# Startup adaLN stream: which shift/scale column groups give a K quarter to VectorE, and where those loads are issued among the TensorE pieces

A Trainium2 kernel in Tile, reviewed for correctness before it was run.

## The reference

~~~python
import jax, jax.numpy as jnp
from jax import lax
import numpy as np
D_MODEL = 2048
BATCH = 1
SEQ = 256
DEPTH = 2
CTX_LEN = 256
GRID_W = 64
D_MIX = D_MODEL
HEAD_DIM = 128
ATTN_W = D_MIX // 2
N_HEADS = ATTN_W // HEAD_DIM
N_KV_HEADS = 2
GQA_GROUP = N_HEADS // N_KV_HEADS
KV_W = N_KV_HEADS * HEAD_DIM
POOL_W = D_MIX // 4
POOL_WINDOWS = (2, 4, 8, 16)
POOL_GROUPS = len(POOL_WINDOWS)
POOL_GC = POOL_W // POOL_GROUPS
FOURIER_W = D_MIX - ATTN_W - POOL_W
FOURIER_GROUPS = 4
FOURIER_GC = FOURIER_W // FOURIER_GROUPS
OFF_Q = 0
OFF_K = OFF_Q + ATTN_W
OFF_V = OFF_K + KV_W
OFF_POOL = OFF_V + KV_W
OFF_FOURIER = OFF_POOL + POOL_W
OFF_GATE = OFF_FOURIER + FOURIER_W
IN_W = OFF_GATE + D_MIX
Q_BLOCK = 128
ROPE_THETA = 10000.0
AXIS_ROT = HEAD_DIM // 2
EPS = 1e-6
kernel_name = "hybrid_gqa_pool_fourier_prefix_dit"
def rmsnorm(x, g):
    xf = x.astype(jnp.float32)
    y = xf * lax.rsqrt(jnp.mean(xf * xf, axis=-1, keepdims=True) + EPS)
    return (y * g.astype(jnp.float32)).astype(x.dtype)
def axial_rope_tables(n):
    rows_count = n // GRID_W
    row = jnp.broadcast_to(jnp.arange(rows_count, dtype=jnp.float32)[:, None], (rows_count, GRID_W)).reshape(-1)
    col = jnp.broadcast_to(jnp.arange(GRID_W, dtype=jnp.float32)[None, :], (rows_count, GRID_W)).reshape(-1)
    inv = ROPE_THETA ** (-jnp.arange(0, AXIS_ROT, 2, dtype=jnp.float32) / AXIS_ROT)
    ang = jnp.stack([row[:, None] * inv, col[:, None] * inv], axis=1)
    return jnp.cos(ang), jnp.sin(ang)
def apply_axial_rope(x, cos, sin):
    B, N, H, _ = x.shape
    xr = x.astype(jnp.float32).reshape(B, N, H, 2, 2, AXIS_ROT // 2)
    x1, x2 = xr[..., 0, :], xr[..., 1, :]
    c = cos[None, :, None]
    s = sin[None, :, None]
    out = jnp.stack([x1 * c - x2 * s, x2 * c + x1 * s], axis=-2)
    return out.reshape(B, N, H, HEAD_DIM).astype(x.dtype)
def attend(qg, keys, vals):
    s = jnp.einsum('bqkgd,bskd->bkgqs', qg, keys, preferred_element_type=jnp.float32) * (HEAD_DIM ** -0.5)
    p = jax.nn.softmax(s, axis=-1).astype(vals.dtype)
    return jnp.einsum('bkgqs,bskd->bqkgd', p, vals)
def latent_attention(q, k, v, kc, vc):
    B, N = q.shape[:2]
    keys = jnp.concatenate([kc, k], axis=1)
    vals = jnp.concatenate([vc, v], axis=1)
    nb = N // Q_BLOCK
    qb = q.reshape(B, nb, Q_BLOCK, N_KV_HEADS, GQA_GROUP, HEAD_DIM).transpose(1, 0, 2, 3, 4, 5)
    o = lax.map(lambda qi: attend(qi, keys, vals), qb)
    return o.transpose(1, 0, 2, 3, 4, 5).reshape(B, N, ATTN_W)
def context_attention(qc, kc, vc):
    B, C = qc.shape[:2]
    qg = qc.reshape(B, C, N_KV_HEADS, GQA_GROUP, HEAD_DIM)
    return attend(qg, kc, vc).reshape(B, C, ATTN_W)
def multiscale_pool(u, pool_w, pool_scale):
    B, N, _ = u.shape
    uf = u.astype(jnp.float32).reshape(B, N, POOL_GROUPS, POOL_GC)
    cs = jnp.concatenate([jnp.zeros((B, 1, POOL_GROUPS, POOL_GC), jnp.float32), jnp.cumsum(uf, axis=1)], axis=1)
    t = jnp.arange(N, dtype=jnp.int32)
    outs = []
    for gi, win in enumerate(POOL_WINDOWS):
        lo = jnp.clip(t - win // 2, 0, N - 1)
        hi = jnp.clip(t + (win - win // 2) - 1, 0, N - 1)
        cnt = (hi - lo + 1).astype(jnp.float32)
        csg = cs[:, :, gi]
        win_sum = jnp.take(csg, hi + 1, axis=1) - jnp.take(csg, lo, axis=1)
        outs.append(win_sum / cnt[None, :, None] - uf[:, :, gi])
    pooled = jnp.stack(outs, axis=2).astype(u.dtype)
    y = jnp.einsum('bngc,gcd->bngd', pooled, pool_w).reshape(B, N, POOL_W)
    return y * pool_scale
def fourier_mix(u, fourier_w):
    B, N, _ = u.shape
    uf = u.astype(jnp.float32).reshape(B, N, FOURIER_GROUPS, FOURIER_GC)
    f = jnp.fft.fft2(uf, axes=(1, 3), norm='ortho').real.astype(u.dtype)
    return jnp.einsum('bngc,gcd->bngd', f, fourier_w).reshape(B, N, FOURIER_W)
def split_proj(p):
    return (p[..., OFF_Q:OFF_K], p[..., OFF_K:OFF_V], p[..., OFF_V:OFF_POOL],
            p[..., OFF_POOL:OFF_FOURIER], p[..., OFF_FOURIER:OFF_GATE], p[..., OFF_GATE:])
def merge_branches(att, u_pool, u_four, g, pool_w, pool_scale, fourier_w, w_out):
    mixed = jnp.concatenate([att, multiscale_pool(u_pool, pool_w, pool_scale), fourier_mix(u_four, fourier_w)], axis=-1)
    return (mixed * jax.nn.silu(g)) @ w_out
def setup_inputs(seed: int = 0) -> dict:
    key = jax.random.key(seed)
    ks = jax.random.split(key, 20)
    f32 = jnp.float32
    nrm = lambda k, shape: jax.random.normal(k, shape, f32)
    return {
        "x": nrm(ks[0], (BATCH, SEQ, D_MODEL)),
        "c": nrm(ks[1], (BATCH, D_MODEL)),
        "ctx": nrm(ks[2], (BATCH, CTX_LEN, D_MODEL)),
        "c_ctx": nrm(ks[3], (D_MODEL,)),
        "ada_w": nrm(ks[4], (DEPTH, D_MODEL, 3 * D_MODEL)) * (0.5 * D_MODEL ** -0.5),
        "ada_b": nrm(ks[5], (DEPTH, 3 * D_MODEL)) * 0.01,
        "norm_g": 1.0 + 0.02 * nrm(ks[6], (DEPTH, D_MODEL)),
        "w_in": nrm(ks[7], (DEPTH, D_MODEL, IN_W)) * (D_MODEL ** -0.5),
        "q_norm_g": 1.0 + 0.02 * nrm(ks[8], (DEPTH, HEAD_DIM)),
        "k_norm_g": 1.0 + 0.02 * nrm(ks[9], (DEPTH, HEAD_DIM)),
        "pool_w": nrm(ks[10], (DEPTH, POOL_GROUPS, POOL_GC, POOL_GC)) * (POOL_GC ** -0.5),
        "pool_scale": 1.0 + 0.02 * nrm(ks[11], (DEPTH, POOL_W)),
        "fourier_w": nrm(ks[12], (DEPTH, FOURIER_GROUPS, FOURIER_GC, FOURIER_GC)) * (FOURIER_GC ** -0.5),
        "w_out": nrm(ks[13], (DEPTH, D_MIX, D_MODEL)) * (D_MIX ** -0.5),
        "final_norm_g": 1.0 + 0.02 * nrm(ks[14], (D_MODEL,)),
    }
def reference(x, c, ctx, c_ctx, ada_w, ada_b, norm_g, w_in, q_norm_g, k_norm_g,
              pool_w, pool_scale, fourier_w, w_out, final_norm_g):
    B, N, _ = x.shape
    C = ctx.shape[1]
    cos, sin = axial_rope_tables(N)
    xc = ctx
    for l in range(DEPTH):
        last = l == DEPTH - 1
        shift, scale, gate = jnp.split(jax.nn.silu(c) @ ada_w[l] + ada_b[l], 3, axis=-1)
        shift_c, scale_c, gate_c = jnp.split(jax.nn.silu(c_ctx) @ ada_w[l] + ada_b[l], 3, axis=-1)
        h = rmsnorm(x, norm_g[l]) * (1.0 + scale[:, None]) + shift[:, None]
        hc = rmsnorm(xc, norm_g[l]) * (1.0 + scale_c) + shift_c
        if last:
            pkv = hc @ w_in[l][:, OFF_K:OFF_POOL]
            kc, vc = pkv[..., :KV_W], pkv[..., KV_W:]
        else:
            qc, kc, vc, upc, ufc, gc = split_proj(hc @ w_in[l])
        kc = rmsnorm(kc.reshape(B, C, N_KV_HEADS, HEAD_DIM), k_norm_g[l])
        vc = vc.reshape(B, C, N_KV_HEADS, HEAD_DIM)
        q, k, v, up, uf, g = split_proj(h @ w_in[l])
        q = apply_axial_rope(rmsnorm(q.reshape(B, N, N_HEADS, HEAD_DIM), q_norm_g[l]), cos, sin)
        k = apply_axial_rope(rmsnorm(k.reshape(B, N, N_KV_HEADS, HEAD_DIM), k_norm_g[l]), cos, sin)
        v = v.reshape(B, N, N_KV_HEADS, HEAD_DIM)
        att = latent_attention(q, k, v, kc, vc)
        out = merge_branches(att, up, uf, g, pool_w[l], pool_scale[l], fourier_w[l], w_out[l])
        x_new = x + gate[:, None] * out
        if not last:
            qc = rmsnorm(qc.reshape(B, C, N_HEADS, HEAD_DIM), q_norm_g[l])
            attc = context_attention(qc, kc, vc)
            outc = merge_branches(attc, upc, ufc, gc, pool_w[l], pool_scale[l], fourier_w[l], w_out[l])
            xc = xc + gate_c * outc
        x = x_new
    return rmsnorm(x, final_norm_g)
_drawn_inputs = setup_inputs
def setup_inputs(seed=0):
    import zlib
    import numpy as np
    out = dict(_drawn_inputs(seed))
    spreads = {}
    factors = {'ctx': 5.366,
     'ada_b': 8.0,
     'norm_g': 8.0,
     'q_norm_g': 8.0,
     'k_norm_g': 8.0,
     'pool_scale': 8.0,
     'final_norm_g': 2.787}
    for name, (base, spread) in spreads.items():
        noise = np.random.default_rng([zlib.crc32(name.encode()), seed]).standard_normal(out[name].shape)
        drawn = base * np.exp(spread * noise) if base else spread * noise
        out[name] = __import__('jax').numpy.asarray(drawn.astype(out[name].dtype))
    for name, factor in factors.items():
        out[name] = (out[name] * factor).astype(out[name].dtype)
    return out
~~~

## The kernel before

This version deadlocked:

~~~text
DeadlockException: Deadlock detected!
Tile gpart_152 (needed by I-431, InstTensorCopy from kernel.py::831) is waiting for a slot of tag 'A0' of pool 'ap' (bufs=1); all of that tag's slots are held by x0_0_85.
Tile sm_69_341 (needed by I-434, InstMatmult from kernel.py::840) is waiting for a slot of tag 'sm' of pool 'sm' (bufs=4); all of that tag's slots are held by sm_25_148, sm_26_149, sm_27_150, sm_79_385.
Tile whi_102_506 (needed by I-508, InstTensorCopy from kernel.py::120) is waiting for a slot of tag 'whi' of pool 'wp' (bufs=3); all of that tag's slots are held by whi_73_346, whi_84_420, whi_87_437.
Tile a0_108_553 (needed by I-554, InstDMACopy from kernel.py::878) is waiting for a slot of tag 'a0' of pool 'st' (bufs=4); all of that tag's slots are held by a0_104_523, a0_89_447, a0_95_487, a0_96_493.
Tile raw_119_645 (needed by I-646, InstDMACopy from kernel.py::126) is waiting for a slot of tag 'raw' of pool 'wp' (bufs=3); all of that tag's slots are held by raw_101_504, raw_105_544, raw_110_586.
If the tiles on a line above must be live at the same time, raise bufs= for their tag or give some of them another tag.
  line 1058, in kernel: with tile.TileContext(nc) as tc:
~~~

Parts that the change does not touch are left out, as marked.

~~~python
import math
from contextlib import ExitStack
import numpy as np
import concourse.bacc as bacc
import concourse.bass as bass
import concourse.tile as tile
from concourse import mybir
from concourse._compat import with_exitstack
from concourse.bass_utils import run_bass_kernel_spmd
F32 = mybir.dt.float32
F32R = mybir.dt.float32r
I32 = mybir.dt.int32
BF16 = mybir.dt.bfloat16
AF = mybir.ActivationFunctionType
ALU = mybir.AluOpType
AX = mybir.AxisListType
P = 128
D = 2048
KT = D // P
N = 256
C = 256
T = N + C
NH = 8
EPS = 1e-6
WINDOWS = (2, 4, 8, 16)
AHEAD = 400
ST = 4
KS = 4
ND = (0, 0, 0, 0, 0, 1, 1, 1, 1, 1)
KG = 2
NE = 3
DLOW = -60
LAG_K = 13.0
PFK, QK, Q0 = 2, 1, 1
RATE = 14
LOOK = 42
LATE = 40
WIDE = 3
TJ = 2
T2 = 11
LEAD = 3
LAG_S, LAG_T, LAG_E, LAG_Q = 4.3, 1.4, 5.6, 0.0
GROUPS = (1, 1, 2, 2, 2, 2, 2, 2, 1, 1)
LOW = -400
CHAIN = 200
PRE = 6
FILL = ((1.69, 1.5, 0.55, 1.43, 1.0), (0.04, 1.61, 0.01, 0.66, 0))
VB, VG, VF, VS, VC, VW = 0, 96, 128, 144, 152, 184
@with_exitstack
def backbone(
    ctx: ExitStack,
    tc: tile.TileContext,
    xT: bass.AP,
    vec: bass.AP,
    ada0: bass.AP,
    adar: bass.AP,
    wb: bass.AP,
    wg: bass.AP,
    wo: bass.AP,
    wot: bass.AP,
    fgr: bass.AP,
    wgs: bass.AP,
    gqk: bass.AP,
    pw: bass.AP,
    fw: bass.AP,
    rope: bass.AP,
    band: bass.AP,
    icnt: bass.AP,
    dft0: bass.AP,
    cc: bass.AP,
    ident: bass.AP,
    out: bass.AP,
):
    nc = tc.nc
    V, S, G, PE = nc.vector, nc.scalar, nc.gpsimd, nc.tensor
    const = ctx.enter_context(tc.tile_pool(name="const", bufs=1))
    hp = ctx.enter_context(tc.tile_pool(name="hp", bufs=1))
    ap_ = ctx.enter_context(tc.tile_pool(name="ap", bufs=1))
    wp = ctx.enter_context(tc.tile_pool(name="wp", bufs=3))
    t2p = ctx.enter_context(tc.tile_pool(name="t2p", bufs=T2))
    sp = ctx.enter_context(tc.tile_pool(name="sp", bufs=4))
    mm = ctx.enter_context(tc.tile_pool(name="mm", bufs=4, space=bass.MemoryType.PSUM))
    sm = ctx.enter_context(tc.tile_pool(name="sm", bufs=4, space=bass.MemoryType.PSUM))
    late = {"f4": ctx.enter_context(tc.tile_pool(name="f4p", bufs=4))}
    count = [0]
    def name(s):
        count[0] += 1
        return f"{s}_{count[0]}"
    def t2(s, shape=(P, 512), dt=F32):
        return t2p.tile(list(shape), dt, tag="t2", name=name(s))
    def mmt():
        return mm.tile([P, 512], F32, tag="mm", name=name("mm"))
    def smt():
        return sm.tile([P, 512], F32, tag="sm", name=name("sm"))
    vt = const.tile([P, VW], F32, name="vt")
    nc.sync.dma_start(vt, vec)
    abq = const.tile([P, 2, 2, KT, 2], F32, name="abq")
    xk = [ap_.tile([P, 4, T], F32, tag=f"A{g}", name=f"x0_{g}") for g in range(4)]
    def load_x(g, n):
        for j in range(0, 4, n):
            nc.sync.dma_start(xk[g][:, j : j + n], xT[:, 4 * g + j : 4 * g + j + n])
    idt = const.tile([P, P], F32, name="idt")
    ones = const.tile([P, P], F32, name="ones")
    V.memset(ones, 1.0)
    epst = const.tile([P, 1], F32, name="epst")
    V.memset(epst, EPS)
    acc = const.tile([P, 64, 2, 2], F32, name="acc")
    V.memset(acc, 0.0)
    ab = [const.tile([P, 2, KT, 2], F32, name=f"ab{l}") for l in range(2)]
    gate = [const.tile([P, KT, 2], F32, name=f"gate{l}") for l in range(2)]
    adab = vt[:, VB : VB + 96]
    ng = vt[:, VG : VG + 32]
    fg = vt[:, VF : VF + 16]
    psc = vt[:, VS : VS + 8]
    def silu(dst, src, tmp):
        S.activation(tmp, src, AF.Tanh, scale=0.5)
        V.tensor_scalar(tmp, tmp, 1.0, 0.5, op0=ALU.add, op1=ALU.mult)
        V.tensor_mul(dst, tmp, src)
    def split(src, hi, lo):
        i = S.copy(hi, src)
        V.tensor_sub(lo, src, hi.bitcast(F32))
        return i
    def wpiece(ap, shape):
        with tc.high_priority(offset=ahead[0]):
            raw = wp.tile(list(shape), F32, tag="raw", name=name("raw"))
            nc.sync.dma_start(raw, ap)
            hi = wp.tile(list(shape), F32R, tag="whi", name=name("whi"))
            lo = wp.tile(list(shape), F32R, tag="wlo", name=name("wlo"))
            pace[0] = split(raw, hi, lo)
        return hi, lo
    pace = [None]
    ahead = [0]
    def store_cb(cvk, tp):
        PE.transpose(tp, cvk, idt)
        crow = t2("crow", (32, P))
        S.copy(crow, tp)
        dp = ctx.enter_context(tc.tile_pool(name="dp", bufs=1, space=bass.MemoryType.DRAM))
        cd = dp.tile([32, P], F32, name="cd")
        late["store"] = lambda: nc.sync.dma_start(cd, crow)
        late["cd"] = cd.rearrange("(v k) p -> v (k p)", v=2)
        late["gd"] = dp.tile([KT, P], F32, name="gd")
    def ada_units():
        rp = late["rp"]
        cbt = None
        segs = (
            [(u, 0) for u in range(16)],
            [(u, 1) for u in range(48)],
            [(u, 0) for u in range(16, 64)],
            [(u, 1) for u in range(48, 64)],
        )
        for seg in segs:
            h = seg[0][1]
            with tc.high_priority(offset=LOW):
                cbt = rp.tile([P, 2, 1024], F32, tag="cbt", bufs=1, name=name("cbt"))
                for v in range(2 if seg[0][0] < 48 else 1):
                    nc.sync.dma_start(cbt[:, v], late["cd"][v, 1024 * h : 1024 * h + 1024].partition_broadcast(P))
            for u, _ in seg:
                with tc.high_priority(offset=LOW):
                    raw = rp.tile([P, 1024], F32, tag="araw", bufs=3, name=name("araw"))
                    d = nc.sync.dma_start(raw, adar[u, h])
                    tc.add_manual_dep(
                        d.ins, pace[0].ins.name, mybir.DependencyInfo(mybir.DependencyClass.Sync, mybir.DependencyReason.DATA)
                    )
                    for v in range(2 if u < 48 else 1):
                        junk = rp.tile([P, 1024], BF16, tag="ajunk", bufs=1, name=name("ajunk"))
# ... lines 166 to 172 left out
    def fill(n=1):
        owed[0] += n
        while owed[0] >= 1 and done[0] < 128:
            owed[0] -= 1
            if next(ada, None) is not None:
                done[0] += 1
    def fill_to(n):
# ... lines 180 to 193 left out
    def rsqrt_small(ss, n, final):
        v = sp.tile([P, n], F32, tag="nv", name=name("nv"))
        V.tensor_scalar(v, ss, 1.0 / P, EPS, op0=ALU.mult, op1=ALU.add)
        y = sp.tile([P, n], F32, tag="ny", name=name("ny"))
        t = sp.tile([P, n], F32, tag="nt", name=name("nt"))
# ... lines 199 to 207 left out
    class H:
        def __init__(self, nt, tag, rot=0):
            self.both = [hp.tile([P, 2, nt], F32R, tag=f"h{(k + rot) % KT}", name=name(tag)) for k in range(KT)]
# ... lines 211 to 224 left out
    class Side:
        def __init__(self):
            self.q, self.t = [], 0.0
        def add(self, key, gen, delay, after=None):
            self.q.append([key, gen, self.t + delay, after])
        def step(self, e):
            try:
# ... lines 232 to 236 left out
        def tick(self, dt):
            self.t += dt
            for e in self.q[:WIDE]:
                if e[2] <= self.t and not any(o[0] == e[3] for o in self.q):
                    self.step(e)
                    return
# ... lines 243 to 245 left out
    side = Side()
    def b_piece(h, accs, kk, hi, lo, ks=0):
        for tt, a in enumerate(accs):
            c = slice(tt * P, tt * P + P)
            for j in range(2):
                k = 2 * kk + j
                mm3(a, h.hi[k][:, c], h.lo[k][:, c], hi[:, j], lo[:, j], k == ks, k == KT - 1)
                side.tick(0.64)
    def b_chunk(l, ch, h, ntt, nfill, ks=0):
        accs = [mmt() for _ in range(ntt)]
        for kk in range(ks // 2, 8):
            hi, lo = wpiece(wb[l, ch, kk], (P, 2, 512))
            b_piece(h, accs, kk, hi, lo, ks)
            fill(nfill)
        return accs
# ... lines 261 to 283 left out
    def pair8(n, rest):
        q8 = late["q8"]
        if n == 4:
            return [q8.tile([P, n, *rest], F32R, tag="q8", name=name("q8")) for _ in range(2)]
        t = q8.tile([P, 2, n, *rest], F32R, tag="q8", name=name("q8"))
# ... lines 289 to 293 left out
    def pool_branch(l, u, mixed, off, nst):
# ... lines 295 to 305 left out
        for g in range(4):
            z = smt()
            for s in range(nst):
                for mt in range(2):
                    for i in range(2):
                        PE.matmul(
                            z[:, s * N : s * N + N], u[i][:, 2 * s + mt, g * P : g * P + P], br[g][:, mt],
                            start=mt == 0 and i == 0, stop=mt == 1 and i == 1,
                        )
            zs = t2("z", (P, nt))
# ... lines 316 to 322 left out
    def f4(s, shape, dt=F32R):
        return late["f4"].tile(list(shape), dt, tag="f4", name=name(s))
# ... lines 325 to 330 left out
    def pool_tables(l):
# ... lines 332 to 336 left out
        for g in range(4):
            bt = t2("band", (P, 2, N))
            nc.sync.dma_start(bt, band[g])
            if g % 2 == 0:
                b2 = f4("bandr", (P, 2, 2, N))
            br.append(b2[:, g % 2])
            S.copy(br[g], bt)
        tabs.update(p=(pwt, it, br))
    def fourier_tables(l):
# ... lines 346 to 348 left out
        dr = wp.tile([P, 2, N], F32, tag="raw", name=name("dft"))
# ... lines 350 to 395 left out
    def rope_tables(l):
# ... lines 397 to 400 left out
        gc = const.tile([P, 2, P], F32, tag="gc", name=name("gc"))
        V.tensor_copy(gc, gt[:, 0:4:2])
        tb_ = []
        for w in range(2):
            tb = const.tile([P, 2, 2, P], F32, tag=f"tab{w}", name=name("tab"))
            for i in range(2):
                V.tensor_mul(tb[:, i], rt[:, i], gt[:, 2 * w + i].unsqueeze(1).to_broadcast([P, 2, P]))
            tb_.append(tb)
        tabs.update(gc=gc, tb=tb_)
    tabs = {}
    def head_rstd(raws, nh, final):
        ss = sp.tile([P, len(raws), nh], F32, tag="ss", name=name("ss"))
        for i, (tt, r) in enumerate(raws):
            sq = t2("sq", (P, nh, P))
            S.activation(sq, r.rearrange("p (h d) -> p h d", d=P), AF.Square)
            V.tensor_reduce(ss[:, i], sq, axis=AX.X, op=ALU.add)
        return rsqrt_small(ss.rearrange("p a b -> p (a b)"), len(raws) * nh, final)
    def rope_one(tt, r, nh, w):
        gc, tb = tabs["gc"], tabs["tb"][w]
# ... lines 420 to 434 left out
    def evac_raw(accs):
        res = []
        with tc.high_priority(offset=AHEAD):
            for tt, a in enumerate(accs):
                r = t2("raw")
                S.copy(r, a)
                res.append((tt, r))
        return res
    def k_prep(kraw, kT):
# ... lines 444 to 456 left out
    def q_prep(qraw, qT, rq):
        rq.append(head_rstd(qraw, 4, P ** -0.5))
        for tt, r in qraw:
            qo = rope_one(tt, r, 4, 0)
# ... lines 461 to 467 left out
    def attention(g, qt, qT, rq, kT, vv, mixed, off):
        rq = rq[0]
        kts = range(4) if qt < 2 else range(2, 4)
        k0, nk = kts[0] * P, len(kts) * P
        c = slice(qt * P, qt * P + P)
        ck = slice(k0, k0 + nk)
        cg = slice(g * P, g * P + P)
        ps = []
        nm = sp.tile([P, 3, 4], F32, tag="nm", name=name("nm"))
        for h in range(4):
# ... lines 478 to 487 left out
            S.activation(p[:, :nk], p[:, :nk], AF.Copy, scale=nm[:, 2, h : h + 1])
            ps.append(p)
            yield 0.64 * nk / T, LAG_S if h == 3 else LAG_Q
        o = smt()
        prev = None
        def pv(i, kt, ph, pl):
            mm3(o, vv[0][:, kt, cg], vv[1][:, kt, cg], ph, pl, i == 0, i == len(kts) - 1)
        for i, kt in enumerate(kts):
            tp = smt()
# ... lines 497 to 510 left out
    def layer(l, h, xs, chunk0):
# ... lines 512 to 520 left out
        for g in (2, 3) if l == 0 else ():
            mixed[g] = ap_.tile([P, 4, T], F32, tag=f"A{g}", name=name("mix"))
# ... lines 523 to 545 left out
        if l == 0:
            mixed[1] = ap_.tile([P, 4, T], F32, tag="A1", name=name("mix"))
# ... lines 548 to 555 left out
        with tc.high_priority(offset=AHEAD):
            for tt, a in enumerate(accs):
                r = t2("kraw", (P, 256))
                S.copy(r, a[:, 0:256])
                kraw.append((tt, r))
                split(a[:, 256:512], vv[0][:, tt], vv[1][:, tt])
        side.add("k", k_prep(kraw, kT), 0.0)
        if l == 0:
# ... lines 564 to 570 left out
            mixed[0] = ap_.tile([P, 4, T], F32, tag="A0", name=name("mix"))
# ... lines 572 to 584 left out
        for m in korder:
            if m not in eg:
                th = gate_evac(a_tile(wg[l, m], h, list(range(KT)), nt, FILL[l][3]), nt)
                if m < 8:
# ... lines 589 to 593 left out
        if l == 0:
            xs = [None] * 4
            for g in (2, 3, 0, 1):
                xs[g] = ap_.tile([P, 4, T], F32, tag=f"A{g}", name=name("x1"))
# ... lines 598 to 603 left out
        rstd = const.tile([P, nt], F32, tag="rstd", name=name("rstd"))
        def finish(k, a, ss_):
# ... lines 606 to 612 left out
            if k == 1:
                dum = sp.tile([P, 1], F32, tag="dum", name=name("dum"))
# ... lines 615 to 631 left out
        for s in range(2):
            a = mmt()
            c = slice(s * N, s * N + N)
            for half, (hi, lo) in enumerate(ws):
                for j in range(8):
                    kk = korder[half * 8 + j]
                    mm3(a[:, :N], hi[:, j], lo[:, j], m.hi[kk][:, c], m.lo[kk][:, c], half + j == 0, half * 8 + j == 15)
                    if s == 1 and half == 0 and j == TJ:
                        late["between"](xs, rstd, total)
            total = finish(k, a, (s,))
# ... lines 642 to 647 left out
    def out_tok(xs, m, korder):
        q8, rp = late["q8"], late["rp"]
        res = [q8.tile([P, D], F32, tag="q8", name=name("res")) for _ in range(2)]
        grow = rp.tile([P, D], F32, tag="cbt", bufs=1, name="grow")
        frow = [rp.tile([P, 1024], F32, tag="araw", bufs=3, name=name("frow")) for _ in range(2)]
# ... lines 653 to 655 left out
        gc = sp.tile([P, KT], F32, tag="gcol", bufs=1, name="gcol")
# ... lines 657 to 662 left out
        dum = sp.tile([P, 1], F32, tag="dum", name=name("dum"))
# ... lines 664 to 673 left out
        rt = [sp.tile([P, 2], F32, tag=f"rt{tt}", bufs=1, name=f"rt{tt}") for tt in range(2)]
        ss = [sp.tile([P, 4], F32, tag=f"ssq{tt}", bufs=1, name=f"ssq{tt}") for tt in range(2)]
        def rows(a, tt, kk, hi, lo):
            c = slice(tt * P, tt * P + P)
            for j in range(2):
                k = korder[2 * kk + j]
                mm3(a, m.hi[k][:, c], m.lo[k][:, c], hi[:, j], lo[:, j], 2 * kk + j == 0, 2 * kk + j == KT - 1)
                side.tick(0.64)
        def evac(a, ch, tt):
# ... lines 683 to 711 left out
        for ch in range(3):
            accs = [mmt() for _ in range(2)]
            for kk in range(8):
                hi, lo = wpiece(wot[ch, kk], (P, 2, 512))
                for tt in range(2):
                    rows(accs[tt], tt, kk, hi, lo)
            if ch == 0:
                side.finish("turn")
# ... lines 720 to 723 left out
        for i in range(8 + LEAD):
            if i < 8:
                if i % 5 < 2:
                    with tc.high_priority(offset=ahead[0]):
                        raw = wp.tile([P, 2, 512], F32, tag="raw", name=name("raw"))
                        nc.sync.dma_start(raw, wot[3, i])
                        hi, lo = f4("whi", (P, 2, 512)), f4("wlo", (P, 2, 512))
                        split(raw, hi, lo)
                    ws.append((hi, lo))
                else:
                    ws.append(wpiece(wot[3, i], (P, 2, 512)))
                rows(accs[0], 0, i, *ws[i])
            if i == 7:
                evac(accs[0], 3, 0)
            if i >= LEAD:
                rows(accs[1], 1, i - LEAD, *ws[i - LEAD])
        evac(accs[1], 3, 1)
    def gate_evac(a, nt):
        with tc.high_priority(offset=AHEAD):
            th = t2("th", (P, nt))
            g = a[:, :nt]
            if nt == N:
                g = t2("gs", (P, N))
                S.copy(g, a[:, N:])
                V.tensor_add(g, g, a[:, :N])
            S.activation(th, g, AF.Tanh, scale=0.5)
            V.scalar_tensor_tensor(th, th, 1.0, g, op0=ALU.add, op1=ALU.mult)
        return th
    for g in range(4):
        load_x(g, 2 if g < 3 else 1)
    cq = [f4("cq", (P, 2, 512), F32) for _ in range(2)]
    h0 = H(T, "h")
    def startup():
        st = tc.tile_pool(name="st", bufs=ST)
        with st as st:
            cs = st.tile([P, KT, 32], F32, tag="cs", bufs=1, name="cs")
            V.memset(cs, 0.0)
            ctmp = st.tile([P, 2 * KT], F32, tag="ctmp", bufs=1, name="ctmp")
            cv = vt[:, VC : VC + 2 * KT]
            S.activation(ctmp, cv, AF.Tanh, scale=0.5)
            dum = sp.tile([P, 1], F32, tag="dum", name="dum0")
            root = S.activation(dum, ctmp[:, 0:1], AF.Sqrt, bias=epst, scale=0.0)
            V.tensor_scalar(ctmp, ctmp, 1.0, 0.5, op0=ALU.add, op1=ALU.mult)
            V.tensor_mul(cs[:, :, 0:2], ctmp.rearrange("p (k v) -> p k v", v=2), cv.rearrange("p (k v) -> p k v", v=2))
            cvk = st.tile([P, 2, KT], F32, tag="cvk", bufs=1, name="cvk")
            V.tensor_copy(cvk, cs[:, :, 0:2].rearrange("p k v -> p v k"))
            rstd = const.tile([P, T], F32, tag="rstd", name="rstd0")
            ss = [smt(), mmt()]
            def stats(g):
                q = [t2("sq") for _ in range(4)]
                for j in range(4):
                    x = xk[g][:, j]
                    if j == 3:
                        V.tensor_mul(q[j], x, x)
                    else:
                        i = S.activation(q[j], x, AF.Square)
                        if g == 0 and j == 0:
                            tc.add_manual_dep(
                                i.ins, root.ins.name, mybir.DependencyInfo(mybir.DependencyClass.NoSync, mybir.DependencyReason.DATA)
                            )
                    if j % 2:
                        V.tensor_add(q[j - 1], q[j - 1], q[j])
                pairs = [(o, c, j) for o, c in zip(ss, halves) for j in (0, 2)]
                for o, c, j in pairs if g == 3 else sorted(pairs, key=lambda e: e[2]):
                    PE.matmul(o[:, :N], ones, q[j][:, c], start=g == 0 and j == 0, stop=g == 3 and j == 2)
            halves = [slice(v * N, v * N + N) for v in range(2)]
            def norm():
                stats(3)
                for o, c in zip(ss, halves):
                    S.activation(rstd[:, c], o[:, :N], AF.Sqrt, bias=epst, scale=1.0 / D)
                for c in halves:
                    V.reciprocal(rstd[:, c], rstd[:, c])
                V.tensor_scalar(adab[:, KT : 2 * KT], adab[:, KT : 2 * KT], 1.0, None, op0=ALU.add)
            first = [mmt() for _ in range(4)]
            early = {}
            gfirst = [smt() for _ in range(NE)]
            accs = []
            part = ap_.tile([P, 4, T], F32, tag="A1", name="part")
            gpart = ap_.tile([P, 4, T], F32, tag="A0", name="gpart")
            backlog, jobs = [], []
            def rows(ready, ch, bs, k, i, b, s0, s1):
                for t, a in enumerate(bs):
                    c = slice(t * P, t * P + P)
                    for n_, (x_, w_) in enumerate(((h0.hi[k], b[0]), (h0.hi[k], b[1]), (h0.lo[k], b[0]))):
                        backlog.append((ready, a, x_[:, c], w_[:, i], s0 and n_ == 0, s1 and n_ == 2))
            def pick(ap, w, k0, n):
                return wpiece(ap[k0 // 2, :, k0 % 2 : k0 % 2 + n], (P, n, w))
            def main(ready, ch, k0, n):
                if ch == 0 and k0 == 0:
                    accs.extend(mmt() for _ in range(4))
                b = pick(wb[0, ch], 512, k0, n)
                for i in range(n):
                    k = k0 + i
                    rows(ready, ch, accs if ch == 0 else first, k, i, b, k == 0, k == (KT if ch == 0 else KS) - 1)
            def gates(ready, w, k0, n):
                if w == 1 and k0 == 0:
                    early.update({8 + i: smt() for i in range(NE)})
                e = pick(wgs[w], NE * P, k0, n)
                for i in range(n):
                    k = k0 + i
                    for t in range(NE):
                        c = slice(t * P, t * P + P)
                        o = early[8 + t] if w else gfirst[t]
                        for n_, (x_, w_) in enumerate(((h0.hi[k], e[0]), (h0.lo[k], e[0]), (h0.hi[k], e[1]))):
                            backlog.append((ready, o, w_[:, i, c], x_, k == 0 and n_ == 0, k == (KT if w else KG) - 1 and n_ == 2))
            def save(dst, src):
                for t, a in enumerate(src):
                    S.copy(dst[:, t], a)
            def work(n):
                while n > 0 and (backlog or jobs):
                    while jobs and len(backlog) < LOOK:
                        f, *a = jobs.pop(0)
                        f(*a)
                    if not backlog or backlog[0][0] > now[0]:
                        return
                    _, o, lt, r, s0, s1 = backlog.pop(0)
                    PE.matmul(o, lt, r, start=s0, stop=s1)
                    if s1 and o is first[-1]:
                        save(part, first)
                    if s1 and o is gfirst[-1]:
                        save(gpart, gfirst)
                    n -= 1
            now = [0]
            def queue(ready, k0, gs):
                for f, kl in ((main, KS), (gates, KG)):
                    jobs.append((f, ready, (k0 < kl) == (f is main), k0, gs))
                for f, kl in ((main, KS), (gates, KG)):
                    if k0 + gs == kl:
                        for k in range(0, kl, 2):
                            jobs.append((f, ready, f is gates, k, 2))
            k0 = 0
            start = [sum(GROUPS[:j]) * P * 4096 for j in range(len(GROUPS))]
            def dvec(j):
                gs, k0, n = GROUPS[j], sum(GROUPS[:j]), P * GROUPS[j] * 1024
                for e in range(ND[j]):
                    if ND[j - 1] < ND[j] and not used[e]:
                        used[e] = True
                        for v in range(2):
                            nc.sync.dma_start(cq[e][:, v], late["cd"][v, 1536 - 512 * e : 2048 - 512 * e].partition_broadcast(P))
                    raw = st.tile([P, 2 * gs, 512], F32, tag="a0", name=name("a0"))
                    pi = start[j] + (3 - e) * n
                    nc.sync.dma_start(raw, ada0[pi : pi + n].rearrange("(p b r) -> p b r", b=2 * gs, r=512))
                    with tc.high_priority(offset=DLOW):
                        for q in range(2 * gs):
                            for v in range(2):
                                V.scalar_tensor_tensor(
                                    t2("junk") if v == 0 else raw[:, q], raw[:, q], 1.0, cq[e][:, v], op0=ALU.mult, op1=ALU.mult,
                                    accum_out=abq[:, e, q // gs, k0 + q % gs, v : v + 1],
                                )
            used = [False, False]
            def piece(j, kk):
                n, w_ = P * GROUPS[j] * 1024, 256 * GROUPS[j]
                raw = st.tile([P, 4, w_], F32, tag="a0", name=name("a0"))
                pi = start[j] + kk * n
                nc.sync.dma_start(raw, ada0[pi : pi + n].rearrange("(p k n) -> p k n", k=4, n=w_))
                return raw
            def ada_part(a, raw, kk, first_, last, w_):
                for i in range(4):
                    PE.matmul(
                        a[32 * i : 32 * i + 32, :w_], cs[:, 4 * kk + i], raw[:, i], start=first_, stop=last, tile_position=(0, 32 * i)
                    )
            def warm(n):
                for _ in range(n):
                    PE.matmul(first[3][:, :P], ones, ones, start=True, stop=True)
            with tc.manual_schedule(engines={mybir.EngineType.PE}):
                warm(10)
                for g in range(3):
                    stats(g)
                norm()
                for j, gs in enumerate(GROUPS):
                    a = smt()
                    w_ = 256 * gs
                    npc = 4 - ND[j]
                    raws = []
                    for kk in range(npc):
                        if j == 1 and kk == 3:
                            late["store"]()
                        if kk == npc - 1 and j + 1 < len(GROUPS):
                            dvec(j + 1)
                        raws.append(piece(j, kk))
                        now[0] = 4 * j + kk + 4 - npc
                        if kk + 4 - npc == (PFK if j else 3):
                            queue(4 * j + 4 + (QK if j else Q0), k0, gs)
                        if j == 0 and kk == 3:
                            nc.sync.dma_start(idt, ident)
                        ada_part(a, raws[kk], kk, kk == 0, kk == npc - 1, w_)
                        if j == 0 and kk < 3:
                            warm(2)
                        if j == 1 and kk < 2:
                            warm(3 - 2 * kk)
                        work(RATE * gs // 2)
                    with tc.high_priority(offset=CHAIN if j == 0 else 0):
                        ev = t2("ev")
                        S.copy(ev[:, :w_], a[:, :w_])
                        if j:
                            work(4)
                        else:
                            warm(3)
                        for q in range(2 * gs):
                            PE.transpose(a[:, q * P : q * P + P], ev[:, q * P : q * P + P], idt)
                        if j:
                            work(4)
                        else:
                            store_cb(cvk, a[:32, 2 * P : 3 * P])
                            warm(2)
                        red = sp.tile([P, 2, gs, 2], F32, tag="red", name=name("red"))
                        V.tensor_reduce(
                            red.rearrange("p w k v -> p (w k) v"), a[:, :w_].rearrange("p (q g r) -> p q r g", g=4, r=32)[:, :, 0:2, :],
                            axis=AX.X, op=ALU.add,
                        )
                        dst = ab[0][:, :, k0 : k0 + gs]
                        bias = adab[:, : 2 * KT].rearrange("p (w k) -> p w k", w=2)[:, :, k0 : k0 + gs]
                        for e in range(ND[j]):
                            V.tensor_add(red, red, abq[:, e, :, k0 : k0 + gs])
                        V.tensor_add(dst, red, bias.unsqueeze(3).to_broadcast([P, 2, gs, 2]))
                        V.tensor_mul(dst[:, 1], dst[:, 1], ng[:, k0 : k0 + gs].unsqueeze(2).to_broadcast([P, gs, 2]))
                        for i in range(gs):
                            k = k0 + i
                            for vs in ((0,), (1,)) if k == 0 else ((0, 1),):
                                make_h(h0, k, xk[k // 4][:, k % 4], rstd, 0, vs)
                    k0 += gs
                now[0] = 10 ** 6
                work(LATE)
                pool_tables(0)
                fourier_loads(0)
                work(10 ** 6)
                rope_tables(0)
        late["q8"] = ctx.enter_context(tc.tile_pool(name="q8p", bufs=2))
        late["rp"] = ctx.enter_context(tc.tile_pool(name="rp", bufs=2))
        fill(PRE)
        return accs, early, part, gpart
    def between(xs, rstd, total):
        fill_to(96)
        ada_cols(ab[1][:, 0], 16, 48)
        ada_cols(ab[1][:, 1], 32, 64)
        scale_cols(ab[1][:, 1], 1)
        late["h1"] = h1 = H(T, "h")
        total()
        for k in range(KT):
            make_h(h1, k, xs[k // 4][:, k % 4], rstd, 1, (0,))
    late["between"] = between
    xs, rstd = layer(0, h0, None, startup)
    h1 = late["h1"]
    x1, rstd1 = xs, rstd
    def make_ctx():
        for k in (8, 9, 10, 11, 12, 13, 14, 15, 0, 1, 2, 3, 4, 5, 6, 7):
            make_h(h1, k, x1[k // 4][:, k % 4], rstd1, 1, (1,))
            if k in (11, 15):
                yield
    late["make_ctx"] = make_ctx
    layer(1, h1, xs, lambda: (b_chunk(1, 0, h1, 2, 0), {}, None, None))
def _order():
    h = N // 2
    return np.concatenate([np.arange(h + 1), N - np.arange(1, h)])
def _tables():
    f8 = np.float64
    t = _order()
    band = np.zeros((4, P, 2, N), np.float32)
    icnt = np.zeros((P, 4, N), np.float32)
    for gi, win in enumerate(WINDOWS):
        lo = np.clip(t - win // 2, 0, N - 1)
        hi = np.clip(t + (win - win // 2) - 1, 0, N - 1)
        cnt = hi - lo + 1
        m = ((t[:, None] >= lo[None]) & (t[:, None] <= hi[None])).astype(np.float32)
        m[np.arange(N), np.arange(N)] -= cnt
        band[gi] = m.reshape(2, P, N).transpose(1, 0, 2)
        icnt[:, gi] = (1.0 / cnt)[None]
    ang = 2 * np.pi * (np.outer(t, t) % N) / N
    d = np.concatenate([np.cos(ang), np.sin(ang)], 1).astype(np.float32)
    dft = d.reshape(2, P, 512).transpose(1, 0, 2)
    dft0 = np.concatenate([dft[:, :, : N // 2 + 1], dft[:, :, N + 1 : N + N // 2]], 2)
    e = np.arange(P)
    an = 2 * np.pi * (np.outer(e, e) % P) / P
    cc = np.stack([np.cos(an), -np.sin(an)], 1).astype(np.float32)
    f4 = np.float32
    inv = (f4(10000.0) ** (-np.arange(0, 64, 2, dtype=f4) / f4(64))).astype(f4)
    row = (t // 64).astype(f4)
    col = (t % 64).astype(f4)
    ag = np.stack([row[:, None] * inv, col[:, None] * inv], 1).astype(f8)
    c4 = np.stack([np.cos(ag), np.cos(ag)], 2).reshape(N, P)
    s4 = np.stack([-np.sin(ag), np.sin(ag)], 2).reshape(N, P)
    rope = np.stack([c4, s4]).astype(f4).reshape(2, 2, P, P).transpose(2, 0, 1, 3)
    return dict(rope=rope, band=band, icnt=icnt, dft0=dft0, cc=cc, ident=np.eye(P, dtype=f4))
def _layout(x, c, ctx, c_ctx, ada_w, ada_b, norm_g, w_in, q_norm_g, k_norm_g, pool_w, pool_scale, fourier_w, w_out, final_norm_g):
    x, c, ctx, c_ctx, ada_w, ada_b, norm_g, w_in, q_norm_g, k_norm_g, pool_w, pool_scale, fourier_w, w_out, final_norm_g = (
        np.asarray(a) for a in (x, c, ctx, c_ctx, ada_w, ada_b, norm_g, w_in, q_norm_g, k_norm_g, pool_w, pool_scale, fourier_w, w_out, final_norm_g)
    )
    def cols(a):
        return a.reshape(-1, P).T
    t = {}
    t["xT"] = np.concatenate([x[0][_order()], ctx[0][_order()]], 0).T.reshape(KT, P, T).transpose(1, 0, 2)
    cv = np.stack([c[0], c_ctx], 0)
    t["vec"] = np.concatenate(
        [cols(ada_b), cols(norm_g), cols(final_norm_g), cols(pool_scale), cv.reshape(2, KT, P).transpose(2, 1, 0).reshape(P, 2 * KT)], 1
    )
    ps, k0 = [], 0
    for gs, nd in zip(GROUPS, ND):
        c = slice(k0 * P, (k0 + gs) * P)
        a0 = np.concatenate([ada_w[0, :, :D][:, c], ada_w[0, :, D : 2 * D][:, c]], 1)
        for q in range(4):
            w = a0[512 * q : 512 * q + 512]
            ps.append((w.reshape(512, 2 * gs, P).transpose(2, 1, 0) if q >= 4 - nd else w.reshape(4, P, 256 * gs).transpose(1, 0, 2)).reshape(-1))
        k0 += gs
    t["ada0"] = np.concatenate(ps, 0)
    ar = np.concatenate([ada_w[0, :, 2 * D :], ada_w[1]], 1)
    t["adar"] = ar.reshape(2, 1024, 64, P).transpose(2, 0, 3, 1)
    wb = np.concatenate([w_in[:, :, 1536:2560], w_in[:, :, 1024:1536], w_in[:, :, 0:1024]], 2)
    t["wb"] = wb.reshape(2, 8, 2, P, 5, 512).transpose(0, 4, 1, 3, 2, 5)
    t["wg"] = w_in[:, :, 2560:].reshape(2, 2, 8, P, KT, P).transpose(0, 4, 1, 3, 2, 5)
    t["wgs"] = np.stack([w_in[0, :, o : o + 384].reshape(8, 2, P, 384).transpose(0, 2, 1, 3) for o in (3968, 3584)])
# ... lines 1034 to 1045 left out
_NAMES = ["xT", "vec", "ada0", "adar", "wb", "wg", "wo", "wot", "fgr", "wgs", "gqk", "pw", "fw", "rope", "band", "icnt", "dft0", "cc", "ident"]
def _result(y):
    return np.ascontiguousarray(y.reshape(N, D)[np.argsort(_order())]).reshape(1, N, D)
def kernel(**inputs):
# ... lines 1050 to 1052 left out
    for n in _NAMES:
        a = arrays[n]
        feeds[f"in_{n}"] = a
        args[n] = nc.dram_tensor(f"in_{n}", a.shape, mybir.dt.from_np(a.dtype), kind="ExternalInput").ap()
    args["out"] = nc.dram_tensor("out_0", (2, P, D), F32, kind="ExternalOutput").ap()
# ... lines 1058 to 1062 left out
~~~

## The change

The startup streams the first layer's shift and scale weights in ten column groups of four K quarters, while TensorE fills its gaps with early projection and gate matmuls. The change hands the last quarter to VectorE from the third group on rather than the sixth, so each such group costs TensorE three pieces instead of four. For groups 2 to 4 the VectorE load is issued right after the group's own first piece. Later groups keep their one-group prefetch, and each TensorE piece is now requested ahead of the VectorE load.

~~~diff
--- before.py
+++ after.py
@@ -25,9 +25,9 @@
 WINDOWS = (2, 4, 8, 16)
 AHEAD = 400
 ST = 4
 KS = 4
-ND = (0, 0, 0, 0, 0, 1, 1, 1, 1, 1)
+ND = (0, 0, 1, 1, 1, 1, 1, 1, 1, 1)
 KG = 2
 NE = 3
 DLOW = -60
 LAG_K = 13.0
@@ -855,9 +855,9 @@
             start = [sum(GROUPS[:j]) * P * 4096 for j in range(len(GROUPS))]
             def dvec(j):
                 gs, k0, n = GROUPS[j], sum(GROUPS[:j]), P * GROUPS[j] * 1024
                 for e in range(ND[j]):
-                    if ND[j - 1] < ND[j] and not used[e]:
+                    if not used[e]:
                         used[e] = True
                         for v in range(2):
                             nc.sync.dma_start(cq[e][:, v], late["cd"][v, 1536 - 512 * e : 2048 - 512 * e].partition_broadcast(P))
                     raw = st.tile([P, 2 * gs, 512], F32, tag="a0", name=name("a0"))
@@ -895,13 +895,15 @@
                     w_ = 256 * gs
                     npc = 4 - ND[j]
                     raws = []
                     for kk in range(npc):
+                        raws.append(piece(j, kk))
                         if j == 1 and kk == 3:
                             late["store"]()
-                        if kk == npc - 1 and j + 1 < len(GROUPS):
+                        if kk == 0 and ND[j] and j < 5:
+                            dvec(j)
+                        if kk == npc - 1 and 5 <= j + 1 < len(GROUPS):
                             dvec(j + 1)
-                        raws.append(piece(j, kk))
                         now[0] = 4 * j + kk + 4 - npc
                         if kk + 4 - npc == (PFK if j else 3):
                             queue(4 * j + 4 + (QK if j else Q0), k0, gs)
                         if j == 0 and kk == 3:
~~~

## The check

The check is the build for the chip, then a run in the instruction-level simulator with its race detector on. The run must end, and the outputs must be finite and agree with the reference within bounds. The ways it can end:

A. it passes
B. a data race: two accesses to the same memory (SBUF, PSUM or DRAM) that nothing orders, a PSUM bank conflict among them
C. a semaphore race: a wait that different increments can meet, or an increment or clear that is not ordered with a wait and can change what the wait sees
D. deadlock or hang: instructions wait on each other for ever, whether the build finds the cycle, the simulator stops, or the run times out
E. NaN or inf turns up in an output or on the way
F. wrong values: finite, but they differ from the reference by more than the check allows
G. a read of memory that was never written or still holds another tile's data, or an access out of bounds
H. the build refuses the kernel: no space, an operand or instruction that the hardware rules do not allow, or a check of the builder such as low-precision accumulation
I. the chip stops the program with an error

## The review, before the run

**Most doubtful: PSUM tag `sm` (4 slots) and SBUF tag `A0` (1 slot) in the fixed TensorE order.** The earlier version stopped here, so the new order needs a recount.

`gpart` is `ap_.tile([P, 4, T], F32, tag="A0", ...)`, the slot of `xk[0]`. That slot frees only after `make_h` has read k = 0..3. With `GROUPS = (1, 1, 2, ...)`, k = 2 and 3 belong to group j=2. Their `make_h` needs `ab[0]`, which comes from the transposes and reduce of j=2's tile `a`.

Under `manual_schedule` TensorE keeps program order. Job sizes are 12 matmuls per k for `main` and 9 per k for `gates`.

- j=0: at kk=3 it queues 12 + 9 with ready 5. `now` is 3, so nothing issues.
- j=1 (`npc`=4, `now` 4..7, `work(7)`): kk=1, 2 and 3 issue those 21. At kk=2 it queues, with ready 9, `main` k=1 (12), `gates` w=0 k=1 (9) and, because k0+gs equals `KG`=2, `gates` w=1 k=0..1 (18). Both trailing `work(4)` calls find 9 > 7.
- j=2, now `npc`=3: kk=0 has `now` = 8+0+1 = 9. `ada_part` writes `a` first, then `work(14)` issues 12 `main` and 2 `gates`.
- j=2, kk=1, `now`=10: `work(14)` issues the last 7 matmuls of `gfirst`, traces `save(gpart, gfirst)`, then issues 7 matmuls into `early[8]` onward.

At the first `early` matmul the `sm` slots hold three `gfirst` tiles and j=2's `a`. All four are taken. The Trainium skill's PSUM page gives eight 2 KiB banks per partition; `mm` and `sm` use four full-bank tiles each, so there is no spare.

The cycle is as follows. `early` waits for a `gfirst` slot, and `gfirst` waits for the copies into `gpart`. `gpart` waits for `x0_0` in `A0`. `x0_0` waits for `make_h` k=2,3, which waits for j=2's third `ada_part` (kk=2) and its transposes. Those stand behind the `early` matmul on TensorE.

This is the cycle of the earlier message: copy I-431 into `gpart`, then matmul I-434 right after the three copies. Setting `ND[2]` to 1 removes one piece, but `now` is offset by `4 - npc`, so `early` still issues inside j=2. Neither `KG`, `QK`, the ready formula nor the `A0` tag changed.

**Second suspect: `part` in `A1` and `mm`.** `part` takes `xk[1]`'s slot, which needs k=4..7, so j=4 must finish. In j=3, `now` is 13, 14, 15 and 3×14 = 42 matmuls issue: 24 into `first` and 18 into `early`. The next `work(4)` starts `accs`, which needs `first`'s four `mm` slots, before j=3's transposes. The same kind of cycle would appear even if the first were removed.

**Checked and found sound**

- Coverage: `dvec(j)` at kk==0 serves j=2..4 and `5 <= j + 1` serves j=5..9, each once.
- `late["cd"]`: the store is traced at j=1 kk=3, before the first read in `dvec(2)`. Both touch a Tile-managed DRAM tile, so the dependency is tracked.
- `cq[0]` loads once under `if not used[e]`; `ND` never exceeds 1, so `cq[1]` is never read.
- `abq`: every column added through `for e in range(ND[j])` was written by `accum_out` for that same group. The unwritten columns of j=0,1 are not read.
- Layout: `_layout` uses `q >= 4 - nd`, which is quarter 3. `pi = start[j] + (3 - e) * n` and the `cq` slice from 1536 agree, with shape [P, 2gs, 512].
- TensorE accumulation: `kk == 0` and `kk == npc - 1` bracket the three pieces.
- Tag `a0` (4 slots): j=2 needs three pieces and one VectorE tile. Putting `piece` ahead of `dvec` helps the order and creates no new wait by itself.
- VectorE operand forms were already traced by the earlier version, so a new refusal there is unlikely.

**Least trust:** the `early` matmuls issued by `work` in j=2 while `gpart` cannot get `A0`.

A 2%, B 0.5%, C 0.5%, D 95%, E 0.3%, F 0.5%, G 0.4%, H 0.7%, I 0.1%

Forecast: D

## The result

The version deadlocked.

~~~text
DeadlockException: Deadlock detected!
Tile gpart_152 (needed by I-441, InstTensorCopy from kernel.py::831) is waiting for a slot of tag 'A0' of pool 'ap' (bufs=1); all of that tag's slots are held by x0_0_85.
Tile sm_69_341 (needed by I-444, InstMatmult from kernel.py::840) is waiting for a slot of tag 'sm' of pool 'sm' (bufs=4); all of that tag's slots are held by sm_25_148, sm_26_149, sm_27_150, sm_79_385.
Tile whi_110_525 (needed by I-527, InstTensorCopy from kernel.py::120) is waiting for a slot of tag 'whi' of pool 'wp' (bufs=3); all of that tag's slots are held by whi_73_346, whi_88_430, whi_91_447.
Tile a0_116_572 (needed by I-573, InstDMACopy from kernel.py::878) is waiting for a slot of tag 'a0' of pool 'st' (bufs=4); all of that tag's slots are held by a0_100_500, a0_112_542, a0_93_457, a0_99_498.
Tile raw_132_679 (needed by I-680, InstDMACopy from kernel.py::126) is waiting for a slot of tag 'raw' of pool 'wp' (bufs=3); all of that tag's slots are held by raw_109_523, raw_113_563, raw_118_605.
If the tiles on a line above must be live at the same time, raise bufs= for their tag or give some of them another tag.
  line 1060, in kernel: with tile.TileContext(nc) as tc:
~~~

## The repair

A later version passed the same check. Against the failing version:

~~~diff
--- before.py
+++ after.py
@@ -19,21 +19,21 @@
 KT = D // P
 N = 256
 C = 256
 T = N + C
 NH = 8
 EPS = 1e-6
 WINDOWS = (2, 4, 8, 16)
 AHEAD = 400
 ST = 4
-KS = 4
+KS = 8
 ND = (0, 0, 1, 1, 1, 1, 1, 1, 1, 1)
-KG = 2
+KG = 4
 NE = 3
 DLOW = -60
 LAG_K = 13.0
 PFK, QK, Q0 = 2, 1, 1
 RATE = 14
 LOOK = 42
 LATE = 40
 WIDE = 3
 TJ = 2
@@ -878,19 +878,19 @@
                 nc.sync.dma_start(raw, ada0[pi : pi + n].rearrange("(p k n) -> p k n", k=4, n=w_))
                 return raw
             def ada_part(a, raw, kk, first_, last, w_):
                 for i in range(4):
                     PE.matmul(
                         a[32 * i : 32 * i + 32, :w_], cs[:, 4 * kk + i], raw[:, i], start=first_, stop=last, tile_position=(0, 32 * i)
                     )
             def warm(n):
                 for _ in range(n):
-                    PE.matmul(first[3][:, :P], ones, ones, start=True, stop=True)
+                    PE.matmul(gfirst[0][:, :P], ones, ones, start=True, stop=True)
             with tc.manual_schedule(engines={mybir.EngineType.PE}):
                 warm(10)
                 for g in range(3):
                     stats(g)
                 norm()
                 for j, gs in enumerate(GROUPS):
                     a = smt()
                     w_ = 256 * gs
                     npc = 4 - ND[j]
~~~

## Which parts matter

Each of these was run through the same check:

- only the part of the repair at lines 28 to 30 (from `KS = 4`) of the failing version: passed the check
- only the part of the repair at lines 887 to 887 (from `PE.matmul(first[3][:, :P], ones, ones, start=True, stop=True)`) of the failing version: deadlocked, as before

## Why

**Fault.** TensorE's fixed order asks for a fifth `sm` bank while all four are held. The constant behind it, `KG = 2`, is untouched by the change, and so is `KS = 4`.

`gpart` is given tag "A0", the single slot of `xk[0]`. That slot holds k = 0..3 and frees after `make_h` has read all four. With `GROUPS = (1, 1, 2, ...)`, k = 2 and 3 belong to j=2. With `KG = 2`, however, `gfirst` ends after k = 1, so `save(gpart, gfirst)` is traced inside j=2.

**Code order in j=2 (`npc` = 3, `now` = 9, 10, 11):**

1. kk=0: `ada_part` writes `a`. `work(14)` issues 12 matmuls into `first` and 2 into `gfirst`.
2. kk=1: `ada_part`, then the last 7 `gfirst` matmuls, then the three copies into `gpart`, then the first matmul into `early`.
3. kk=2: the third `ada_part`. After it come the transposes, the reduce and `make_h` for k = 2, 3.

The tool agrees. `I-441` is the copy at line 831 and `I-444` the matmul at line 840, so `I-441` to `I-443` fit the three copies.

The names fit as well. `gates` draws three `smt()` names and then raw, whi and wlo, so `sm_69` as the first `early` tile makes the held `whi_73` its weight piece. All three jobs are popped at j=1 kk=2, since the backlog goes 14, 26, 35 (below `LOOK` = 42). The remaining names of j=1 are a0 (75), ev (76) and red (77). `sm_79` is therefore j=2's `a` if the `make_h` call draws one name, and its body is left out. The holders `sm_25` to `sm_27` are `gfirst`.

**Cycle.**
- The `early` matmul at kk=1 waits for a `gfirst` bank.
- That bank waits for the copies, and the copies wait for `gpart`'s slot, held by `x0_0`.
- `x0_0` waits for `make_h` of k = 2, 3.
- That waits for j=2's third `ada_part` and transposes, which stand later on TensorE than the `early` matmul.

The `whi`, `a0` and `raw` lines are consistent with loads piling up behind a stopped TensorE. Apart from `whi_73`, their holders are not traced here.

The change moves `dvec` and `piece` and drops one piece of j=2. `now` is offset by `4 - npc`, so `early` still issues inside j=2. Both versions report the same `sm_69`, `sm_79`, `gpart_152` and `x0_0_85`.

**Repair.** The run with only `KS = 8` and `KG = 4` passed, so these two lines are the cure.

With `KG = 4`, `gfirst` itself reads `h0` for k = 0..3. By the time its last matmul can run, every `make_h` reader of `x0_0` has been produced. `early` is queued at j=2 with ready 13, so its first matmul issues in j=3, after j=2's transposes. With `KS = 8`, the same holds for `part`, tag "A1" and k = 4..7. The circular wait is gone rather than hidden.

By the counts, `KS = 4` would close a second cycle even with `KG = 4`. j=3 issues 42 matmuls (24 + 18), which completes `first`. The next `work(4)` then starts `accs` before j=3's transposes, while `part` needs k up to 7 from j=4. No run separates the two constants, so this is not run.

The `warm` line, `first[3]` to `gfirst[0]`, deadlocked as before when run alone, and it is not needed for the pass. Its purpose is not shown.

## On a chip

The build refuses this version, so nothing reaches a chip. If the same order were emitted with semaphores, TensorE would stand at a wait that only its own later instructions could satisfy, and the kernel would hang. The Trainium skill's page on debugging hangs lists an unsatisfiable set of semaphore waits as a cause, but no such run is shown.

## The review in hindsight

The forecast was right, and the cause was the one the repair removes. The deciding step was the count for j=2: "j=2, kk=1, `now`=10: `work(14)` issues the last 7 matmuls of `gfirst`, traces `save(gpart, gfirst)`, then issues 7 matmuls into `early[8]` onward." That put the bank request ahead of the third `ada_part`, and the tool's ids, the first copy at `I-441` and the matmul at `I-444`, match it.

A second useful step was to test whether the changed lines touch the old cycle at all. The review noted that `now` is offset by `4 - npc` and that `KG`, `QK`, the ready formula and the `A0` tag were unchanged.

The `A1` suspicion fits `KS` being raised together with `KG`, though no run isolates it. No real flaw stands out.

## What to carry to other kernels

When a tile takes the slot of an older tile, list every access to the older tile, reads and writes. Check that, on an engine kept in program order, none of the work those readers need comes after an instruction that waits for the new tile, directly or through other slots. In the passing run each partial sum is saved into a reused slot after the sum itself has consumed the `h0` tiles that `make_h` derived from the old contents; other readers of the old tile still have to be checked. When a change answers a deadlock message, recount the named waiter and holder in the new order; here the loads moved but that order did not change, and the same deadlock came back.
